# A change to a kernel

A Trainium2 kernel in raw Bass. Each change is traced through the code before it is run; then its result is given, and at the end why.

## The inputs

From the reference program:

~~~python
D_MODEL = 1024
BATCH = 1
SEQ = 256
DEPTH = 1
N_META = 16
GDN_HEADS = 8
GDN_DK = 128
GDN_DV = 128
CONV_WIDTH = 4
CHUNK = 64
ATT_HEADS = 8
ATT_KV_HEADS = 2
ATT_HD = 128
ATT_GROUP = ATT_HEADS // ATT_KV_HEADS
IDX_HEADS = 8
IDX_HD = 64
TOPK_MAX = 256
Q_BLOCK = 128
ROPE_THETA = 10000.0
D_FF = 4 * D_MODEL
EPS = 1e-6
GDN_QK_W = GDN_HEADS * GDN_DK
GDN_V_W = GDN_HEADS * GDN_DV
ATT_Q_W = ATT_HEADS * ATT_HD
ATT_KV_W = ATT_KV_HEADS * ATT_HD
SPLITS = (GDN_QK_W, GDN_QK_W, GDN_V_W, GDN_V_W, GDN_HEADS, GDN_HEADS,
          ATT_Q_W, ATT_KV_W, ATT_KV_W, IDX_HEADS * IDX_HD, IDX_HD, IDX_HEADS,
          D_MODEL, D_MODEL)
N_IN = sum(SPLITS)
DEPTH_2 = 2
N_A_LAYERS = DEPTH_2 // 2
N_B_LAYERS = DEPTH_2 - N_A_LAYERS
RET_HEADS = 4
RET_QK_DIM = D_MODEL // RET_HEADS
RET_V_DIM = 2 * RET_QK_DIM
RET_CHUNK = 128
DIFF_HEAD_DIM = 64
DIFF_HEADS = D_MODEL // (2 * DIFF_HEAD_DIM)
D_FF_2 = ((8 * D_MODEL // 3 + 127) // 128) * 128
CONV_WIDTH_2 = 3
ROPE_BASE = 10000.0
def setup_inputs(seed=0):
    out = dict(first_inputs(seed))
    for name, value in second_inputs(seed + 1).items():
        if name != "x":
            out[name + "_2"] = value
    return out
def setup_inputs(seed=0):
    import zlib
    import numpy as np
    out = dict(_drawn_inputs(seed))
    spreads = {}
    factors = {'post_mlp_norm': 2.693,
     'a_norm_post_2': 4.49,
     'kv_norm_2': 5.011,
     'b_norm_pre_2': 7.735,
     'b_norm_post_2': 63.671,
     'b_subln_2': 58.531,
     'ffn_norm_pre_2': 2.99,
     'ffn_norm_post_2': 4.402,
     'ffn_conv_b_2': 3.004}
    for name, (base, spread) in spreads.items():
        noise = np.random.default_rng([zlib.crc32(name.encode()), seed]).standard_normal(out[name].shape)
        drawn = base * np.exp(spread * noise) if base else spread * noise
        out[name] = __import__('jax').numpy.asarray(drawn.astype(out[name].dtype))
    for name, factor in factors.items():
        out[name] = (out[name] * factor).astype(out[name].dtype)
    return out
~~~

## The kernel

This version passes the check below. Parts that the changes do not touch are left out, as marked.

~~~python
import math
from contextlib import ExitStack
import numpy as np
import concourse.bass as bass
from concourse import mybir
F32 = mybir.dt.float32
F32R = mybir.dt.float32r
ALU = mybir.AluOpType
ACT = mybir.ActivationFunctionType
AX = mybir.AxisListType
P = 128
D = 1024
KT = D // P
# ... lines 14 to 16 left out
SEQ = 256
# ... lines 18 to 30 left out
STREAM = [("small", 1), ("qkv", 12), ("iq", 2), ("av", 1), ("ak", 1), ("aq", 4), ("gb", 4), ("z", 4),
          ("ga", 4), ("wbd", 4), ("wbg", 4), ("wout", 4), ("up", 16), ("down", 16), ("rq", 4), ("rk", 4),
          ("rv", 8), ("rg", 8), ("ro", 8), ("fu0", 22), ("fd0", 12), ("dk", 4), ("dv", 4), ("dq", 4),
          ("do", 4), ("fu1", 22), ("fd1", 12)]
FIRST = {}
_at = 0
for _name, _count in STREAM:
    FIRST[_name] = _at
# ... lines 39 to 52 left out
          ("levels", 7 * 128), ("cosa", T1), ("sina", T1), ("cosi", T1), ("sini", T1), ("turna", 128),
          ("turni", 128), ("past", 2 * T1)]
CONST2 = [("rcos", SEQ), ("rsin", SEQ), ("decay", 4 * SEQ), ("past2", 2 * SEQ)]
CCOL = {}
_at = 0
for _name, _count in CONST1:
    CCOL[_name] = _at
    _at += _count
NC1 = _at
_at = 0
for _name, _count in CONST2:
    CCOL[_name] = _at
    _at += _count
NC2 = _at
NLEVEL = 7
# ... lines 68 to 73 stand in the diff
    def __init__(self, eng, sem):
        self.eng, self.sem, self.n = eng, sem, 0
    def link(self, ins):
        ins.then_inc(self.sem, 1)
        self.n = self.n + 1
        self.eng.wait_ge(self.sem, self.n)
def slots(eng, name, step, body=4, chain=None, links=0, lead=0):
    first, count = FIRST[name], dict(STREAM)[name]
    for j in range(lead):
        step(first + j, 0, j)
    loops = (count - lead) // body if count - lead >= 2 * body else 0
    if loops:
        before = chain.n if chain else 0
        with eng.Fori(0, loops) as it:
            if chain:
                chain.n = before + it * (links * body)
            for j in range(lead, lead + body):
                step(first + j, it, j)
        if chain:
            chain.n = before + loops * links * body
    for j in range(lead + loops * body, count):
        step(first + j, 0, j)
def program(nc, stream, params, const1, const2, x_in, y_out):
    ctx = ExitStack()
    with ctx:
# ... lines 99 to 101 left out
        def at(name, off, shape, dt=F32):
            return nc.alloc_sbuf_tensor_at(name, shape, dt, offset=base + off)
# ... lines 104 to 114 left out
        ones = nxt("ones", [P, P])
        eps = nxt("eps", [P, 2])
# ... lines 117 to 131 left out
        rstd = nxt("rstd", [P, T1])
        rcol = nxt("rcol", [P, 2])
        rhead = rstd[0:16]
# ... lines 135 to 139 left out
        B = HB + 8704
# ... lines 141 to 187 left out
        glo = at("glo", B + 100864, [P, 8, SEQ], F32R)
        merged = at("merged", B + 51712, [P, 8, SEQ])
        rt = at("rt", B + 82944, [P, 2, 2, SEQ])
        ut = at("ut", B + 87040, [P, 2, 2, SEQ])
        uhi = at("uhi", B + 17408, [P, 32, SEQ], F32R)
        ulo = at("ulo", B + 50176, [P, 32, SEQ], F32R)
        rq = at("rq", B + 17408, [P, 8, SEQ])
        rk = at("rk", B + 25600, [P, 8, SEQ])
        rv = at("rv", B + 33792, [P, 2, 2048])
        rg = at("rg", B + 50176, [P, 16, SEQ])
        rp = at("rp", B + 66560, [P, 4, 384])
        ro = at("ro", B + 72704, [P, 16, SEQ])
        rsq = at("rsq", B + 89088, [P, 2, 4, SEQ])
        rrn = at("rrn", B + 97280, [P, 2, SEQ])
        rt1 = at("rt1", B + 99328, [P, 2, SEQ])
        rt2 = at("rt2", B + 101376, [P, 2, SEQ])
        rcs = at("rcs", B + 103424, [P, 2, SEQ])
        rhi = at("rhi", B, [P, 16, SEQ], F32R)
        rlo = at("rlo", B + 17408, [P, 16, SEQ], F32R)
        fhi = at("fhi", B + 17408, [P, FT2, SEQ], F32R)
        flo = at("flo", B + 39936, [P, FT2, SEQ], F32R)
        ft = at("ft", B + 62464, [P, 2, 2, SEQ])
        fy = at("fy", B + 70656, [P, 2, 2, SEQ])
        fs = at("fs", B + 66560, [P, 2, SEQ])
        fu = at("fu", B + 68608, [P, 2, SEQ])
        x2hi = at("x2hi", B + 17408, [P, 8, SEQ], F32R)
        x2lo = at("x2lo", B + 25600, [P, 8, SEQ], F32R)
        dk = at("dk", B + 33792, [P, 8, SEQ])
        dq = at("dq", B + 41984, [P, 8, SEQ])
        dv = at("dv", B + 50176, [P, 2, 1024])
        lm2 = at("lm2", B + 58368, [P, 16, SEQ])
        am = at("am", B + 74752, [P, 8, SEQ])
        aT = at("aT", B + 84992, [P, 2, 2, P])
        lm2s = (at("lm2a", B + 100864, [P, 16, P]), lm2)
        ams = (at("ama", B + 109056, [P, 8, P]), am)
# ... lines 223 to 228 left out
        HEADS = {"ng": (og, gsq, ghi, glo), "nd": (do, dsq, dhi, dlo)}
        PS = [ctx.enter_context(nc.psum_tensor(f"lin{n}", [P, 2, 512], F32)) for n in range(2)]
        AUX = [ctx.enter_context(nc.psum_tensor(f"aux{n}", [P, 512], F32)) for n in range(4)]
        def sem(name):
            return ctx.enter_context(nc.semaphore(name))
# ... lines 234 to 236 left out
        slot_done = sem("slot_done")
        pair_free = [sem(f"pair_free{n}") for n in range(2)]
# ... lines 239 to 251 left out
        def S(name):
            if name not in named:
                named[name] = sem(name)
            return named[name]
# ... lines 256 to 270 left out
        def fill(name, it=0):
            bank, n, per = USE[name]
            if n > 1 or per:
                nc.tensor.wait_ge(aux_free[bank], n - 1 + it * per)
            return AUX[bank]
        def is_full(ins, name):
            ins.then_inc(aux_full[USE[name][0]], 1)
        def full(eng, name, it=0):
            bank, n, per = USE[name]
            eng.wait_ge(aux_full[bank], n + it * per)
            return AUX[bank]
        def is_free(ins, name):
            ins.then_inc(aux_free[USE[name][0]], 1)
# ... lines 284 to 312 left out
        for hh in range(16):
# ... lines 314 to 366 left out
        for hh in range(4):
            use(hh, f"rs{hh}")
        for hh in range(5):
# ... lines 370 to 394 left out
        def load_hi(s0, it):
            if s0 >= NSLOT:
                return
            nc.scalar.wait_ge(w_loaded[s0 % 4], 16 * (s0 // 4 + 1) + 16 * it)
            if s0 >= RAW_N:
                nc.scalar.wait_ge(slot_done, s0 - RAW_N + 1 + 4 * it)
            nc.scalar.copy(whi[:, s0 % 4], raw[:, s0 % 4]).then_inc(hi_ready, 1)
        def load_lo(s0, it):
            if s0 >= NSLOT:
                return
            nc.vector.wait_ge(hi_ready, s0 + 1 + 4 * it)
            nc.vector.tensor_tensor(wlo[:, s0 % 4], raw[:, s0 % 4], whi[:, s0 % 4].bitcast(F32),
                                    ALU.subtract).then_inc(lo_ready, 1)
        def slot_in(s0, it):
            nc.tensor.wait_ge(lo_ready, s0 + 1 + 4 * it)
        def pair_in(u0, it, per):
            if u0 >= 2:
                nc.tensor.wait_ge(pair_free[u0 % 2], u0 // 2 + it * per)
        def mm3(out, s0, kt, cols, hi, lo, start, stop, swap=False):
# ... lines 414 to 421 left out
        def feature_slot(s0, pair, hi, lo, tiles=(0, 1), kts=KT, k0=0, start=True, stop=True, ready=None,
                         sums=None):
            T = hi.shape[-1]
            for t in tiles:
                for kt in range(kts):
                    if ready and t == 0 and kt % 2 == 0:
                        nc.tensor.wait_ge(S(ready), kt // 2 + 1)
                        if sums and kt:
                            pe_sum_input(sums, kt // 2 - 1)
                    ins = mm3(PS[pair][:, t, 0:T], s0, kt, slice(t * P, t * P + P), hi[:, k0 + kt], lo[:, k0 + kt],
                              start and kt == 0, stop and kt == kts - 1)
                if sums and t == 0:
                    pe_sum_input(sums, 3)
            return ins
# ... lines 436 to 456 left out
        pair_first = {}
# ... lines 458 to 461 left out
        def pe_layer(name, hi, lo, body=4, lead=0, ready=None, norm=None, sums=None):
            def step(s0, it, j):
                u0 = pair_first[name] + j
                slot_in(s0, it)
                pair_in(u0, it, body // 2)
                feature_slot(s0, u0 % 2, hi, lo, ready=ready if j == 0 else None,
                             sums=sums if j == 0 else None).then_inc(slot_done, 1)
                if norm and j:
                    pe_sum_squares(norm, u0 - 1, j - 1)
            slots(nc.tensor, name, step, body, lead=lead)
        def pe_groups(name, hi, lo, group, kts_last, body, norm=None, ready=None):
            def step(s0, it, j):
# ... lines 474 to 486 left out
                ins.then_inc(slot_done, 1)
# ... lines 488 to 490 left out
        def pe_sum_squares(norm, u, g):
            b = fill("norm_" + norm) if g == 0 else AUX[USE["norm_" + norm][0]]
            nc.tensor.wait_ge(pair_free[u % 2], u // 2 + 1)
# ... lines 494 to 514 left out
        def bc(a, n):
            return a.unsqueeze(1).to_broadcast([a.shape[0], n, a.shape[1]])
        def wide(a, w):
            return a.rearrange("p (n w) -> p n w", w=w)
        def after(eng, name, it=0):
            bank, n, per = USE[name]
            eng.wait_ge(aux_free[bank], n + it * per)
        def pair_done(eng, u):
            eng.wait_ge(pair_free[u % 2], u // 2 + 1)
# ... lines 524 to 528 left out
        def _(sp):
# ... lines 530 to 537 left out
            with sp.Fori(1, NSLOT // 4) as it:
                for r in range(4):
                    sp.wait_ge(slot_done, it * 4 + (r - 3))
                    sp.dma_start(raw[:, r], stream[bass.ds(it * 4 + r, 1)].rearrange("o p k n -> (o p) k n")).then_inc(w_loaded[r], 16)
            for s in range(NSLOT // 4 * 4, NSLOT):
                sp.wait_ge(slot_done, s - 3)
# ... lines 544 to 547 left out
        def pool_body(pool, own):
# ... lines 549 to 572 left out
            for k in range(2):
                def tail(s0, it, j):
# ... lines 575 to 582 left out
                    nc.gpsimd.tensor_tensor(flo[:, bass.ds(j + 4 * it, 1)], fu[:, s0 % 2].unsqueeze(1),
                                            fhi[:, bass.ds(j + 4 * it, 1)].bitcast(F32), ALU.subtract).then_inc(S("f_lo"), 1)
                slots(pool, f"fu{k}", tail)
        def act_pre(act, name, hi, gain, after_h, until=0):
            if until:
                act.wait_ge(slot_done, until)
            for c in range(4):
# ... lines 590 to 594 left out
                nc.scalar.activation(sq[:, a, 0:SEQ], hx[:, a], ACT.Square).then_inc(S("sq_" + name), 1)
# ... lines 596 to 609 left out
        def act_high_mix(act):
            for c in range(4):
                act.wait_ge(S("xf_mix"), c + 1)
                a = slice(2 * c, 2 * c + 2)
                nc.scalar.copy(xhi[:, a], xf[:, a]).then_inc(S("xhi_mix"), 1)
        def act_layer_out(act, name, norm):
            group = GROUP.get(name, 1)
            for j in range(dict(STREAM)[name]):
                s = FIRST[name] + j
                act.wait_ge(slot_done, s + 1)
                if j % group == group - 1:
# ... lines 621 to 623 left out
                    nc.scalar.activation(sq[:, 2 * g:2 * g + 2, 0:SEQ], PS[u % 2][:, :, 0:SEQ], ACT.Square)\
                        .then_inc(pair_free[u % 2], 1)
# ... lines 626 to 628 left out
        def act_body(act, own):
            act.wait_ge(set_up, 1)
            for c in range(4):
# ... lines 632 to 634 left out
                nc.scalar.activation(sq[:, a], h[:, a], ACT.Square).then_inc(S("sq_mix"), 1)
# ... lines 636 to 640 left out
            act.wait_ge(slot_done, 1)
            nc.scalar.copy(ik[:], PS[0][:, 0, 0:T1])
            nc.scalar.copy(small[:, 0:2, :], wide(PS[0][:, 1, 0:64], 32)[:, :, 0:24])
            nc.scalar.copy(small[0:META, 2, :], PS[0][0:META, 1, 64:88]).then_inc(pair_free[0], 1)
            load_hi(3, 0)
            act.wait_ge(par_in, 16)
            def conv(s0, it, j):
                u0 = pair_first["qkv"] + j
                act.wait_ge(slot_done, s0 + 1 + 4 * it)
                for t in range(2):
                    col = (2 * j + t) * 4 + 3 + it * 32
                    ins = nc.scalar.activation(ctmp[:, u0 % 2, t], PS[u0 % 2][:, t, 0:T1], ACT.Copy,
                                               scale=pdyn("conv", col))
                ins.then_inc(S("conv_tap"), 1)
                load_hi(s0 + 3, it)
                act.wait_ge(pair_free[u0 % 2], u0 // 2 + 1 + 2 * it)
# ... lines 657 to 659 left out
            for name, dst in (("iq", iq[:]), ("av", av[:]), ("ak", ak[:]), ("aq", aq[:])):
                for j in range(dict(STREAM)[name]):
                    s = FIRST[name] + j
                    u = pair_first[name] + j
                    act.wait_ge(slot_done, s + 1)
                    if name == "av":
                        nc.scalar.copy(av[:, 0:2], PS[u % 2][:, :, 0:NCOL])
                        nc.scalar.copy(av[0:META, 2], PS[u % 2][0:META, 0, NCOL:2 * NCOL]).then_inc(pair_free[u % 2], 1)
                    elif name == "ak":
                        nc.scalar.copy(ak[:], PS[u % 2][:, :, 0:T1]).then_inc(pair_free[u % 2], 1)
                    else:
                        nc.scalar.copy(dst[:, 2 * j:2 * j + 2], PS[u % 2][:, :, META:T1]).then_inc(pair_free[u % 2], 1)
                    load_hi(s + 3, 0)
            gates = {"gb": (gbs, ACT.Sigmoid), "z": (zs, ACT.Silu), "ga": (gas, ACT.Sigmoid)}
            def gate_out(n):
# ... lines 675 to 677 left out
                act.wait_ge(slot_done, s + 1)
                nc.scalar.activation(dst[:, 2 * j:2 * j + 2], PS[u % 2][:, :, META:T1], func)\
                    .then_inc(pair_free[u % 2], 1)
# ... lines 681 to 731 left out
            for g in range(2):
                after(act, f"pv1_{g}")
                nc.scalar.copy(shi[:, 4 * g:4 * g + 4], yo[:, 4 * g:4 * g + 4]).then_inc(S("shi"), 1)
# ... lines 735 to 737 left out
            for name in ("wbg",):
                for j in range(4):
                    act.wait_ge(S("merged"), j + 1)
                    nc.scalar.copy(xhi[:, 2 * j:2 * j + 2, 0:SEQ], merged[:, 2 * j:2 * j + 2]).then_inc(S("mhi"), 1)
# ... lines 742 to 744 left out
            def up(s0, it, j):
                u0 = pair_first["up"] + j
                load_hi(s0 + 3, it)
                act.wait_ge(pair_free[u0 % 2], u0 // 2 + 1 + 2 * it)
# ... lines 749 to 755 left out
        def act_gdn(act, own):
            for w, dst in enumerate((sqq, sqk)):
                nc.scalar.activation(dst[:], qkv[:, 8 * w:8 * w + 8], ACT.Square).then_inc(S("l2sq"), 1)
# ... lines 759 to 766 left out
            nc.scalar.activation(gtmp[:, 1], gtmp[:, 1], ACT.Ln, bias=ones[:, 0:1]).then_inc(S("g_ln"), 1)
# ... lines 768 to 773 left out
            for s, probs in enumerate(PROBLEMS):
                n = len(probs)
                for g in range(seg(probs)):
# ... lines 777 to 780 left out
                    is_free(nc.scalar.activation(eg[:, 4 * g:4 * g + m], wide(AUX[USE[name][0]][:, 0:m * P], P), ACT.Exp),
# ... lines 782 to 784 left out
                for g in range(seg(probs)):
                    m = min(4, n - 4 * g)
                    b = full(act, f"vt{s}_{g}")
                    for q in range(m):
                        p_ = probs[4 * g + q]
                        ins = nc.scalar.activation(vbs[s][:, 4 * g + q], b[:, q * P:q * P + P], ACT.Copy,
                                                   scale=bcg[:, 0, p_:p_ + 1])
                    is_free(ins, f"vt{s}_{g}")
                if s == 0:
                    continue
                def level(kind, it=0):
                    for a, g in TOGETHER[s]:
                        m = min(4, len(PROBLEMS[a]) - 4 * g)
                        name = f"{kind}_x{a}_{g}"
                        b = full(act, name, it)
                        is_free(nc.scalar.copy(xss[a][:, 4 * g:4 * g + m], wide(b[:, 0:m * P], P)), name)
# ... lines 801 to 803 left out
                if s == 1:
                    b = full(act, "v0_0")
                    is_free(nc.scalar.copy(vn[:, 0:1], wide(b[:, 0:P], P)), "v0_0")
                for g in range(2):
                    b = full(act, f"v{s}_{g}")
                    is_free(nc.scalar.copy(vn[:, 4 * g:4 * g + 4], wide(b[:], P)), f"v{s}_{g}")
                for g in range(2):
                    b = full(act, f"o{s}_{g}")
                    is_free(nc.scalar.copy(og[:, 4 * g:4 * g + 4, (s - 1) * P:s * P], wide(b[:], P)), f"o{s}_{g}")
            head_norm_act(act, "ng")
        def act_head_root(act, name, heads, T, scale):
            b = full(act, name)
            is_free(nc.scalar.activation(rhead[0:heads, 0:T], b[0:heads, 0:T], ACT.Sqrt, scale=scale,
                                         bias=eps[0:heads, 0:1]), name)
        def head_norm_act(act, tag):
# ... lines 819 to 821 left out
            src, squares, hi, _ = HEADS[tag]
            nc.scalar.activation(squares[:], src[:], ACT.Square).then_inc(S(tag + "sq"), 1)
            act_head_root(act, tag + "sum", 8, SEQ, 1.0 / P)
            for n in range(4):
                act.wait_ge(S(tag + "f"), n + 1)
                a = slice(2 * n, 2 * n + 2)
                nc.scalar.copy(hi[:, a], src[:, a]).then_inc(S(tag + "hi"), 1)
        def act_second(act, own):
            act_pre(act, "ret", xhi, "a_pre", "h_postmlp")
            for name in ("rq", "rk"):
                for j in range(4):
                    s = FIRST[name] + j
                    act.wait_ge(slot_done, s + 1)
                    load_hi(s + 3, 0)
            act_token_scale(act, "ret")
            def values(s0, it, j):
                u0 = pair_first["rv"] + j
                act.wait_ge(slot_done, s0 + 1 + 4 * it)
                for c in range(2):
                    ins = nc.scalar.activation(rv[:, c, bass.ds(j * NCOL + 4 * NCOL * it, NCOL)],
                                               PS[u0 % 2][:, c, 0:NCOL], ACT.Copy, scale=rcol[:, c:c + 1])
# ... lines 843 to 874 stand in the diff
            for name in ("dk", "dv", "dq"):
                if name == "dv":
                    for kt in range(KT):
                        ins = nc.scalar.activation(x2hi[:, kt], hx[:, kt], ACT.Copy, scale=pcol("b_pre", kt))
                    ins.then_inc(S("x2hi"), 1)
                    act.wait_ge(S("lam"), 1)
                    nc.scalar.activation(lamt[:, 2:4], lamt[:, 0:2], ACT.Exp).then_inc(S("lam_exp"), 1)
                    act_token_scale(act, "diff")
                for j in range(4):
                    s, u = FIRST[name] + j, pair_first[name] + j
                    act.wait_ge(slot_done, s + 1)
                    if name == "dv":
                        for c in range(2):
                            ins = nc.scalar.activation(dv[:, c, j * NCOL:(j + 1) * NCOL], PS[u % 2][:, c, 0:NCOL],
                                                       ACT.Copy, scale=rcol[:, c:c + 1])
                        ins.then_inc(pair_free[u % 2], 1)
                    load_hi(s + 3, 0)
            for t in range(2):
                W = P + t * P
                for n in range(4):
                    act.wait_ge(S("rmax2"), 4 * t + n + 1)
                    for q in range(4 * n, 4 * n + 4):
                        ins = nc.scalar.activation(lm2s[t][:, q, 0:W], lm2s[t][:, q, 0:W], ACT.Exp,
                                                   bias=dmax[:, t, q:q + 1], accum_out=dsum[:, t, q:q + 1])
                    ins.then_inc(S("exp2"), 1)
            for t in range(2):
                W = P + t * P
                for hh in range(H1 + 1):
                    if hh < H1:
                        b = full(act, f"dt{t}_{hh}")
                        if hh >= 2 or t:
                            done = hh - 2 if hh >= 2 else hh + 6
                            if done % 4 == 3:
                                full(act, f"dp{t if hh >= 2 else t - 1}_{done // 4}")
                            else:
                                act.wait_ge(S("dp_mm"), pv_count(t if hh >= 2 else t - 1, done))
                        is_free(nc.scalar.copy(aT[:, hh % 2, 0:1 + t], wide(b[:, 0:W], P)), f"dt{t}_{hh}")
                    if hh % 4 == 0 and hh:
                        g = hh // 4 - 1
                        b = full(act, f"dp{t}_{g}")
                        is_free(nc.scalar.copy(do[:, 4 * g:4 * g + 4, t * P:t * P + P], wide(b[:], P)), f"dp{t}_{g}")
# ... lines 916 to 918 left out
        def act_ffn(act, own, k):
            act_pre(act, f"ffn{k}", xhi, f"f_pre{k}", ["h_postret", "h_postdiff"][k], FIRST[f"fu{k}"])
            def conv(s0, it, j):
                u0 = pair_first[f"fu{k}"] + j
                n0 = k * FT2 + j
                p = s0 % 2
                act.wait_ge(pair_free[u0 % 2], u0 // 2 + 1 + 2 * it)
                if n0 >= 2:
                    act.wait_ge(S("f_prod"), n0 - 1 + 4 * it)
                for t in range(2):
                    ins = nc.scalar.activation(ft[:, p, t], fy[:, p, t], ACT.Identity,
                                               scale=pdyn(f"f_conv{k}", (t * FT2 + j) * 3 + 2 + 12 * it),
                                               bias=pdyn(f"f_bias{k}", t * FT2 + j + 4 * it))
                ins.then_inc(S("f_tap"), 1)
                load_hi(s0 + 3, it)
# ... lines 934 to 936 left out
                nc.scalar.copy(fhi[:, bass.ds(j + 4 * it, 1)], fu[:, p].unsqueeze(1)).then_inc(S("f_hi"), 1)
            slots(act, f"fu{k}", conv)
            act_layer_out(act, f"fd{k}", f"postffn{k}")
        def dve_mix(dve, own):
            after(dve, "norm_mix")
            own.link(nc.vector.reciprocal(rstd[:], rstd[:]))
            def low(c):
                dve.wait_ge(S("xhi_mix"), c + 1)
                a = slice(2 * c, 2 * c + 2)
                nc.vector.tensor_tensor(xlo[:, a], xf[:, a], xhi[:, a].bitcast(F32), ALU.subtract)\
                    .then_inc(S("xlo_mix"), 1)
# ... lines 948 to 955 left out
        def dve_root(dve, name):
            after(dve, "norm_" + name)
            nc.vector.reciprocal(rcol[:], rcol[:]).then_inc(S("rcol_" + name), 1)
            full(dve, "rstd_" + name)
        def dve_post(dve, own, name, gain, layer, follow=None):
            dve_root(dve, name)
            b = AUX[USE["rstd_" + name][0]]
            def low(c):
                nxt_name, nxt_gain, lo, hi = follow
                dve.wait_ge(S("xhi_" + nxt_name), c + 1)
                for kt in (2 * c, 2 * c + 1):
                    ins = nc.vector.scalar_tensor_tensor(lo[:, kt, 0:SEQ], hx[:, kt], pcol(nxt_gain, kt),
                                                         hi[:, kt, 0:SEQ].bitcast(F32), ALU.mult, ALU.subtract)
                ins.then_inc(S("xlo_" + nxt_name), 1)
# ... lines 970 to 980 left out
            if follow:
                low(3)
                after(dve, "norm_" + follow[0])
                nc.vector.reciprocal(rstd[:, 0:SEQ], rstd[:, 0:SEQ]).then_inc(S("r_" + follow[0]), 1)
# ... lines 985 to 993 left out
        def dve_body(dve, own):
# ... lines 995 to 1000 left out
            def conv(s0, it, j):
# ... lines 1002 to 1012 left out
                ins.then_inc(pair_free[u0 % 2], 1)
# ... lines 1014 to 1017 left out
            todo = list(rotations())
# ... lines 1019 to 1077 left out
            for g in range(2):
                dve.wait_ge(S("shi"), g + 1)
                nc.vector.tensor_tensor(slo[:, 4 * g:4 * g + 4], yo[:, 4 * g:4 * g + 4],
                                        shi[:, 4 * g:4 * g + 4].bitcast(F32), ALU.subtract).then_inc(S("slo"), 1)
            dve.wait_ge(lo_ready, FIRST["wbd"] + 3)
            dve_gdn(dve, own)
            for j in range(4):
                s, u = FIRST["wbg"] + j, pair_first["wbg"] + j
                a = slice(2 * j, 2 * j + 2)
                dve.wait_ge(slot_done, s + 1)
                nc.vector.tensor_tensor(merged[:, a], PS[u % 2][:, :, 0:SEQ], gas[:, a], ALU.mult)\
                    .then_inc(pair_free[u % 2], 1)
# ... lines 1090 to 1097 left out
            def up(s0, it, j):
                u0 = pair_first["up"] + j
                p = u0 % 2
                dve.wait_ge(slot_done, s0 + 1 + 4 * it)
                if j >= 2:
                    dve.wait_ge(S("uhi"), j - 1 + 4 * it)
                nc.vector.scalar_tensor_tensor(rt[:, p], PS[p][:, :, 0:SEQ], 0.0, bc(rstd[:, 0:SEQ], 2), ALU.max,
                                               ALU.mult).then_inc(pair_free[p], 1)
                load_lo(s0 + 3, it)
                dve.wait_ge(pair_free[p], u0 // 2 + 1 + 2 * it)
# ... lines 1108 to 1116 left out
        def dve_gdn(dve, own):
            own.link(nc.vector.tensor_tensor(gtmp[:, 0], small[:, :, 8:16], bc(pcol("dtb", 0, 8), 3), ALU.add))
            nc.vector.tensor_scalar(top8[:, 0:1], ones[:, 0:1], 1.0, None, ALU.mult).then_inc(S("g_arg"), 1)
            def branch(j):
                s, u = FIRST["wbd"] + j, pair_first["wbd"] + j
                dve.wait_ge(slot_done, s + 1)
# ... lines 1123 to 1125 left out
                nc.vector.tensor_tensor(m1[:, 2 * j:2 * j + 2], PS[u % 2][:, :, 0:SEQ], gbs[:, 2 * j:2 * j + 2],
                                        ALU.mult).then_inc(pair_free[u % 2], 1)
# ... lines 1128 to 1135 left out
            nc.vector.reciprocal(rhead[:, 0:T1], rhead[:, 0:T1]).then_inc(S("l2r"), 1)
# ... lines 1137 to 1149 left out
            nc.vector.tensor_reduce(bcg[:, :, 16:17], wide(sel16[:], 8), AX.X, ALU.add).then_inc(S("bcg"), 1)
# ... lines 1151 to 1156 left out
            nc.vector.tensor_tensor(ktsc[:, 8:9], b[:, 28:29], gcum[:, 16:17], ALU.subtract).then_inc(S("ktsc"), 1)
# ... lines 1158 to 1165 left out
            for s, probs in enumerate(PROBLEMS):
# ... lines 1167 to 1245 left out
                for g in range(ng):
                    a = slice(4 * g, 4 * g + 4)
                    b = full(dve, f"r{s}_{g}")
                    after(dve, f"vt{s}_{g}")
                    is_free(nc.vector.tensor_tensor(vb[:, a], vb[:, a], wide(b[:], P), ALU.subtract), f"r{s}_{g}")
                if s == 1:
                    for g in range(2):
                        b = full(dve, f"s{s}_{g}")
                        full(dve, f"o{s}_{g}")
# ... lines 1255 to 1258 left out
                        is_free(ins, f"s{s}_{g}")
            dve_head_norm(dve, own, "ng", "gdn")
        def dve_head_norm(dve, own, tag, gain):
            x, _, hi, lo = HEADS[tag]
            after(dve, tag + "sum")
            nc.vector.reciprocal(rhead[0:8, 0:SEQ], rhead[0:8, 0:SEQ]).then_inc(S(tag + "r"), 1)
            for n in range(4):
                a = slice(2 * n, 2 * n + 2)
                b = full(dve, f"{tag}{n}")
                is_free(nc.vector.scalar_tensor_tensor(x[:, a], x[:, a], pcol(gain), wide(b[:], SEQ), ALU.mult, ALU.mult),
                        f"{tag}{n}")
                after(dve, f"{tag}{n}")
# ... lines 1271 to 1275 left out
            for n in range(4):
                a = slice(2 * n, 2 * n + 2)
                dve.wait_ge(S(tag + "hi"), n + 1)
                nc.vector.tensor_tensor(lo[:, a], x[:, a], hi[:, a].bitcast(F32), ALU.subtract)\
                    .then_inc(S(tag + "lo"), 1)
# ... lines 1281 to 1293 left out
        def dve_second(dve, own):
            dve.wait_ge(c2_in, 16)
            nc.vector.tensor_tensor(rcs[:, 0], cst("rcos", t=c2), rstd[:, 0:SEQ], ALU.mult)
            own.link(nc.vector.tensor_tensor(rcs[:, 1], cst("rsin", t=c2), rstd[:, 0:SEQ], ALU.mult))
            cos, sin = rcs[:, 0], rcs[:, 1]
            for name, dst in (("rq", rq), ("rk", rk)):
                for j in range(4):
                    s, u = FIRST[name] + j, pair_first[name] + j
                    dve.wait_ge(slot_done, s + 1)
                    x = PS[u % 2][:, :, 0:SEQ]
                    nc.vector.tensor_tensor(rt1[:], x, bc(cos, 2), ALU.mult)
                    nc.vector.tensor_tensor(rt2[:], x, bc(sin, 2), ALU.mult).then_inc(pair_free[u % 2], 1)
                    pair_done(dve, u)
                    nc.vector.tensor_tensor(dst[:, 2 * j], rt1[:, 0], rt2[:, 1], ALU.subtract)
                    own.link(nc.vector.tensor_tensor(dst[:, 2 * j + 1], rt1[:, 1], rt2[:, 0], ALU.add))
                    load_lo(s + 3, 0)
            nc.vector.tensor_scalar(top8[:, 0:1], ones[:, 0:1], 1.0, None, ALU.mult).then_inc(S("rqk"), 1)
            dve_idle_layer("rv")
            for hh in range(4):
                b = full(dve, f"rs{hh}")
# ... lines 1314 to 1339 stand in the diff
            for name, dst in (("dk", dk), ("dv", None), ("dq", dq)):
                if name == "dv":
                    dve.wait_ge(S("x2hi"), 1)
                    for kt in range(KT):
                        ins = nc.vector.scalar_tensor_tensor(x2lo[:, kt], hx[:, kt], pcol("b_pre", kt), x2hi[:, kt].bitcast(F32),
                                                             ALU.mult, ALU.subtract)
                    ins.then_inc(S("x2lo"), 1)
                    for n in range(2):
                        own.link(nc.vector.tensor_tensor(am[:, n, 0:64], pcol("lam", 128 * n, 64), pcol("lam", 128 * n + 64, 64),
                                                         ALU.mult))
                    nc.vector.tensor_reduce(lamt[:, 0:2].unsqueeze(2), am[:, 0:2, 0:64], AX.X, ALU.add).then_inc(S("lam"), 1)
                    dve.wait_ge(S("lam_exp"), 1)
                    own.link(nc.vector.scalar_tensor_tensor(lamt[:, 4:5], lamt[:, 2:3], LAMBDA_INIT, lamt[:, 3:4], ALU.add,
                                                            ALU.subtract))
                for j in range(4):
                    s, u = FIRST[name] + j, pair_first[name] + j
                    if dst is not None:
                        dve.wait_ge(slot_done, s + 1)
                        nc.vector.tensor_tensor(dst[:, 2 * j:2 * j + 2], PS[u % 2][:, :, 0:SEQ], bc(rstd[:, 0:SEQ], 2),
                                                ALU.mult).then_inc(pair_free[u % 2], 1)
                    load_lo(s + 3, 0)
            for t in range(2):
                W = P + t * P
                past = cst("past2", t=c2, lo=t * SEQ, n=W)
                for n in range(4):
                    for c in range(2):
                        name = f"ds{t}_{n}_{c}"
                        b = full(dve, name)
                        is_free(nc.vector.scalar_tensor_tensor(lm2s[t][:, 4 * n + c:4 * n + c + 3:2, 0:W],
                                                               wide(b[:], SEQ)[:, :, 0:W], 64 ** -0.5, bc(past, 2),
                                                               ALU.mult, ALU.add), name)
                    for c in range(2):
                        after(dve, f"ds{t}_{n}_{c}")
                    nc.vector.tensor_reduce(dmax[:, t, 4 * n:4 * n + 4].unsqueeze(2), lm2s[t][:, 4 * n:4 * n + 4, 0:W],
                                            AX.X, ALU.max, negate=True).then_inc(S("rmax2"), 1)
            for t in range(2):
                W = P + t * P
                for n in range(4):
                    dve.wait_ge(S("exp2"), 4 * t + n + 1)
                    own.link(nc.vector.reciprocal(dinv[:, t, 4 * n:4 * n + 4], dsum[:, t, 4 * n:4 * n + 4]))
                    own.link(nc.vector.tensor_scalar(dinv2[:, t, 2 * n:2 * n + 2], dinv[:, t, 4 * n + 1:4 * n + 4:2],
# ... lines 1381 to 1384 left out
                    own.link(ins)
                    for hh in (2 * n, 2 * n + 1):
                        nc.vector.scalar_tensor_tensor(ams[t][:, hh, 0:W], lm2s[t][:, 2 * hh, 0:W],
                                                       dinv[:, t, 2 * hh:2 * hh + 1], lm2s[t][:, 2 * hh + 1, 0:W],
                                                       ALU.mult, ALU.subtract).then_inc(S("am"), 1)
# ... lines 1390 to 1393 left out
        def dve_ffn(dve, own, k, follow=None):
            def conv(s0, it, j):
                u0 = pair_first[f"fu{k}"] + j
                p = s0 % 2
                dve.wait_ge(slot_done, s0 + 1 + 4 * it)
                nc.vector.tensor_tensor(fy[:, p], PS[u0 % 2][:, :, 0:SEQ], bc(rstd[:, 0:SEQ], 2), ALU.mult)\
                    .then_inc(pair_free[u0 % 2], 1)
                load_lo(s0 + 2, it)
# ... lines 1402 to 1434 left out
        def pe_body(pe):
# ... lines 1436 to 1442 left out
            ins.then_inc(slot_done, 1)
            pe_layer("qkv", xhi, xlo, lead=4)
            pe.wait_ge(c1_in, 16)
            todo = list(rotations())
            for step in PROJECT:
                if isinstance(step, tuple):
# ... lines 1449 to 1458 left out
                    ins.then_inc(slot_done, 1)
# ... lines 1460 to 1474 left out
            def gate_slot(n):
# ... lines 1476 to 1479 left out
                feature_slot(s, u % 2, xhi, xlo).then_inc(slot_done, 1)
# ... lines 1481 to 1545 left out
        def pe_gdn(pe):
            def branch(j):
# ... lines 1548 to 1550 left out
                feature_slot(s, u % 2, shi, slo).then_inc(slot_done, 1)
# ... lines 1552 to 1576 left out
            for s, probs in enumerate(PROBLEMS):
# ... lines 1578 to 1680 left out
                for g in range(2):
                    after(pe, f"last_y{s}_{2 * g}")
                    after(pe, f"last_y{s}_{2 * g + 1}")
                    after(pe, f"r{s}_{g}")
                    b = fill(f"v{s}_{g}")
# ... lines 1686 to 1689 left out
                    is_full(ins, f"v{s}_{g}")
                for g in range(2):
                    after(pe, f"v{s}_{g}")
                    b = fill(f"o{s}_{g}")
# ... lines 1694 to 1697 left out
                    is_full(ins, f"o{s}_{g}")
                    if s < 2:
                        b = fill(f"s{s}_{g}")
# ... lines 1701 to 1703 left out
                        is_full(ins, f"s{s}_{g}")
            pe_head_norm(pe, "ng")
        def pe_head_sums(pe, name, parts, T, heads):
            b = fill(name)
# ... lines 1708 to 1715 left out
            is_full(ins, name)
        def pe_head_norm(pe, tag):
            pe_head_sums(pe, tag + "sum", ((HEADS[tag][1], tag + "sq", 1),), SEQ, 8)
            pe.wait_ge(S(tag + "r"), 1)
            for n in range(4):
                b = fill(f"{tag}{n}")
# ... lines 1722 to 1725 left out
                is_full(ins, f"{tag}{n}")
        def pe_tokens(pe, name, hi, lo):
            def step(s0, it, j):
                u0 = pair_first[name] + j
                slot_in(s0, it)
                pair_in(u0, it, 2)
                for c in range(2):
                    ins = token_slot(s0, PS[u0 % 2][:, c, 0:NCOL], hi, lo, slice(0, NCOL), P, c * P)
                ins.then_inc(slot_done, 1)
            slots(pe, name, step)
        def pe_second(pe):
            x_hi, x_lo = xhi[:, :, 0:SEQ], xlo[:, :, 0:SEQ]
            pe_layer("rq", x_hi, x_lo, ready="xlo_ret", sums="ret")
            pe_layer("rk", x_hi, x_lo)
            pe_token_scale(pe, "ret")
            pe_tokens(pe, "rv", x_hi, x_lo)
            pe.wait_ge(S("rqk"), 1)
            for hh in range(4):
                b = fill(f"rs{hh}")
                for e in range(2):
                    nc.tensor.matmul(b[:, 0:SEQ], rk[:, 2 * hh + e, 0:P], rq[:, 2 * hh + e], start=e == 0, stop=e == 1)
                for e in range(2):
# ... lines 1748 to 1776 stand in the diff
            pe_layer("dk", x_hi, x_lo, ready="xlo_diff", sums="diff")
            pe_token_scale(pe, "diff")
            pe_tokens(pe, "dv", x_hi, x_lo)
            pe.wait_ge(S("x2lo"), 1)
            pe_layer("dq", x2hi, x2lo)
            pair_done(pe, pair_first["dq"] + 2)
            pair_done(pe, pair_first["dq"] + 3)
            for t in range(2):
                W = P + t * P
                for n in range(4):
                    for c in range(2):
                        b = fill(f"ds{t}_{n}_{c}")
                        r = slice(64 * c, 64 * c + 64)
                        for q in range(2):
                            ins = nc.tensor.matmul(b[:, q * SEQ:q * SEQ + W], dq[r, 2 * n + q, t * P:t * P + P],
                                                   dk[r, 2 * n + q, 0:W], start=True, stop=True)
                        is_full(ins, f"ds{t}_{n}_{c}")
            for t in range(2):
                for hh in range(H1 + 1):
                    if hh < H1:
                        pe.wait_ge(S("am"), t * H1 + hh + 1)
                        b = fill(f"dt{t}_{hh}")
                        for c in range(1 + t):
                            ins = nc.tensor.transpose(b[:, c * P:c * P + P], ams[t][:, hh, c * P:c * P + P], ident)
                        is_full(ins, f"dt{t}_{hh}")
                    if hh:
                        g = hh - 1
                        after(pe, f"dt{t}_{g}")
                        name = f"dp{t}_{g // 4}"
                        b = fill(name) if g % 4 == 0 else AUX[USE[name][0]]
# ... lines 1807 to 1809 left out
                        if g % 4 == 3:
                            is_full(ins, name)
# ... lines 1812 to 1814 left out
            pe_layer("do", dhi, dlo, ready="ndlo", norm="postdiff")
            pe_post(pe, "postdiff", "do")
            pe_ffn(pe, 1)
        def pe_ffn(pe, k):
            pe_layer(f"fu{k}", xhi[:, :, 0:SEQ], xlo[:, :, 0:SEQ], lead=2, ready=f"xlo_ffn{k}",
# ... lines 1820 to 1824 left out
        def _(pool):
            own = Chain(pool, pool_own)
            nc.gpsimd.memset(ones[:], 1.0)
            nc.gpsimd.memset(eps[:, 0:1], EPS)
            nc.gpsimd.memset(eps[:, 1:2], P * EPS)
# ... lines 1830 to 1851 left out
def constants():
# ... lines 1853 to 1855 left out
    up = i[:, None] <= i[None, :]
# ... lines 1857 to 1865 left out
    for tag, dim in (("a", 128), ("i", 64)):
# ... lines 1867 to 1870 left out
        for m in range(P):
            lo = m % dim < dim // 2
# ... lines 1873 to 1888 left out
    at = np.cumsum([0, 1024, 1024, 1024, 1024, 8, 8, 1024, 256, 256, 512, 64, 8, 1024, 1024])
# ... lines 1890 to 1937 left out
~~~

## The check

Each version is built for the chip and then run in the instruction-level simulator with its race detector on. The run must end, and the outputs must be finite and agree with the reference within bounds. A version can fail by a data race, a semaphore race, a deadlock, NaN or inf, wrong values, a read of memory that it has not written, or a refusal by the build. The simulator fills memory that was never written with NaN and refuses most reads of bytes that still belong to an earlier tile.

## Change 1, to the kernel above

~~~diff
--- before.py
+++ after.py
@@ -68,6 +68,11 @@
 SUMS = 508
 PROJECT = [("iq", 0), ("iq", 1), 0, ("av", 0), 1, 2, ("ak", 0), ("aq", 0), 3, 4, ("aq", 1), 5, ("aq", 2), 6, ("aq", 3), 7,
            ("gb", 0), 8]
+RETENTION = [("gate", 0), ("gate", 1), ("product", 0), ("readout", 0), ("gate", 2), ("product", 1), ("readout", 1),
+             ("gate", 3), ("squares", 0), ("root", 0), ("product", 2), ("readout", 2), ("gate", 4), ("finish", 0),
+             ("squares", 1), ("root", 1), ("product", 3), ("readout", 3), ("high", 0), ("gate", 5), ("finish", 1),
+             ("low", 0), ("squares", 2), ("root", 2), ("high", 1), ("gate", 6), ("finish", 2), ("low", 1),
+             ("squares", 3), ("root", 3), ("high", 2), ("gate", 7), ("finish", 3), ("low", 2), ("high", 3), ("low", 3)]
 GATE_SLOTS = [(name, j) for name in ("gb", "z", "ga") for j in range(4)]
 CHUNKS = [(META, P), (META + P, P), (0, META)]
 class Chain:
@@ -843,32 +848,34 @@
                 ins.then_inc(pair_free[u0 % 2], 1)
                 load_hi(s0 + 3, it)
             slots(act, "rv", values)
-            def gate(s0, it, j):
-                u0 = pair_first["rg"] + j
-                load_hi(s0 + 3, it)
-                act.wait_ge(pair_free[u0 % 2], u0 // 2 + 1 + 2 * it)
-                g = rg[:, bass.ds(2 * j + 8 * it, 2)]
+            def gate(j):
+                s, u = FIRST["rg"] + j, pair_first["rg"] + j
+                load_hi(s + 3, 0)
+                pair_done(act, u)
+                g = rg[:, 2 * j:2 * j + 2]
                 nc.scalar.activation(g, g, ACT.Silu).then_inc(S("rg"), 1)
-            slots(act, "rg", gate)
-            for hh in range(6):
-                if hh < 4:
-                    if hh >= 2:
-                        full(act, f"rn{hh - 2}")
-                    for e in range(2):
-                        b = full(act, f"ro{hh}_{e}")
-                        nc.scalar.copy(ro[:, 4 * hh + 2 * e:4 * hh + 2 * e + 2], wide(b[:], SEQ))
-                        is_free(nc.scalar.activation(rsq[:, hh % 2, 2 * e:2 * e + 2], wide(b[:], SEQ), ACT.Square),
-                                f"ro{hh}_{e}")
-                if 1 <= hh <= 4:
-                    b = full(act, f"rn{hh - 1}")
-                    if hh >= 3:
-                        act.wait_ge(S("ro_done"), hh - 2)
-                    is_free(nc.scalar.activation(rrn[:, (hh - 1) % 2], b[:, 0:SEQ], ACT.Sqrt, scale=1.0 / 512,
-                                                 bias=eps[:, 0:1]), f"rn{hh - 1}")
+            def readout(hh):
                 if hh >= 2:
-                    a = slice(4 * hh - 8, 4 * hh - 4)
+                    full(act, f"rn{hh - 2}")
+                for e in range(2):
+                    b = full(act, f"ro{hh}_{e}")
+                    nc.scalar.copy(ro[:, 4 * hh + 2 * e:4 * hh + 2 * e + 2], wide(b[:], SEQ))
+                    is_free(nc.scalar.activation(rsq[:, hh % 2, 2 * e:2 * e + 2], wide(b[:], SEQ), ACT.Square),
+                            f"ro{hh}_{e}")
+            def root(hh):
+                b = full(act, f"rn{hh}")
+                if hh >= 2:
                     act.wait_ge(S("ro_done"), hh - 1)
-                    nc.scalar.copy(rhi[:, a], ro[:, a]).then_inc(S("rhi"), 1)
+                is_free(nc.scalar.activation(rrn[:, hh % 2], b[:, 0:SEQ], ACT.Sqrt, scale=1.0 / 512, bias=eps[:, 0:1]),
+                        f"rn{hh}")
+            def high(hh):
+                a = slice(4 * hh, 4 * hh + 4)
+                act.wait_ge(S("ro_done"), hh + 1)
+                nc.scalar.copy(rhi[:, a], ro[:, a]).then_inc(S("rhi"), 1)
+            todo = {"gate": gate, "readout": readout, "root": root, "high": high}
+            for name, n in RETENTION:
+                if name in todo:
+                    todo[name](n)
             act_layer_out(act, "ro", "postret")
             act_ffn(act, own, 0)
             act_pre(act, "diff", xhi, "kv", "h_postffn0")
@@ -1314,26 +1321,28 @@
                 dec = cst("decay", t=c2, lo=hh * SEQ, n=SEQ)
                 nc.vector.tensor_tensor(rp[:, hh, 0:SEQ], b[:, 0:SEQ], dec, ALU.mult)
                 is_free(nc.vector.tensor_tensor(rp[:, hh, SEQ:384], b[:, SEQ:384], dec[:, 0:P], ALU.mult), f"rs{hh}")
-            def gate(s0, it, j):
-                u0 = pair_first["rg"] + j
-                dve.wait_ge(slot_done, s0 + 1 + 4 * it)
-                nc.vector.tensor_tensor(rg[:, bass.ds(2 * j + 8 * it, 2)], PS[u0 % 2][:, :, 0:SEQ],
-                                        bc(rstd[:, 0:SEQ], 2), ALU.mult).then_inc(pair_free[u0 % 2], 1)
-                load_lo(s0 + 3, it)
-            slots(dve, "rg", gate)
-            dve.wait_ge(S("rg"), 8)
-            for hh in range(5):
-                if hh < 4:
-                    a = slice(4 * hh, 4 * hh + 4)
-                    after(dve, f"rn{hh}")
-                    own.link(nc.vector.reciprocal(rrn[:, hh % 2], rrn[:, hh % 2]))
-                    own.link(nc.vector.tensor_tensor(ro[:, a], ro[:, a], bc(rrn[:, hh % 2], 4), ALU.mult))
-                    nc.vector.tensor_tensor(ro[:, a], ro[:, a], rg[:, a], ALU.mult).then_inc(S("ro_done"), 1)
-                if hh:
-                    a = slice(4 * hh - 4, 4 * hh)
-                    dve.wait_ge(S("rhi"), hh)
-                    nc.vector.tensor_tensor(rlo[:, a], ro[:, a], rhi[:, a].bitcast(F32), ALU.subtract)\
-                        .then_inc(S("rlo"), 1)
+            def gate(j):
+                s, u = FIRST["rg"] + j, pair_first["rg"] + j
+                dve.wait_ge(slot_done, s + 1)
+                nc.vector.tensor_tensor(rg[:, 2 * j:2 * j + 2], PS[u % 2][:, :, 0:SEQ], bc(rstd[:, 0:SEQ], 2),
+                                        ALU.mult).then_inc(pair_free[u % 2], 1)
+                load_lo(s + 3, 0)
+            def finish(hh):
+                a = slice(4 * hh, 4 * hh + 4)
+                after(dve, f"rn{hh}")
+                own.link(nc.vector.reciprocal(rrn[:, hh % 2], rrn[:, hh % 2]))
+                own.link(nc.vector.tensor_tensor(ro[:, a], ro[:, a], bc(rrn[:, hh % 2], 4), ALU.mult))
+                dve.wait_ge(S("rg"), 2 * hh + 2)
+                nc.vector.tensor_tensor(ro[:, a], ro[:, a], rg[:, a], ALU.mult).then_inc(S("ro_done"), 1)
+            def low(hh):
+                a = slice(4 * hh, 4 * hh + 4)
+                dve.wait_ge(S("rhi"), hh + 1)
+                nc.vector.tensor_tensor(rlo[:, a], ro[:, a], rhi[:, a].bitcast(F32), ALU.subtract)\
+                    .then_inc(S("rlo"), 1)
+            todo = {"gate": gate, "finish": finish, "low": low}
+            for name, n in RETENTION:
+                if name in todo:
+                    todo[name](n)
             dve_idle_layer("ro")
             dve_post(dve, own, "postret", "a_post", "ro", ("ffn0", "f_pre0", xlo, xhi))
             dve_ffn(dve, own, 0, ("diff", "kv", xlo, xhi))
@@ -1748,29 +1757,36 @@
                     ins = nc.tensor.matmul(b[:, SEQ:384], rk[:, 2 * hh + e, P:SEQ], rq[:, 2 * hh + e, P:SEQ],
                                            start=e == 0, stop=e == 1)
                 is_full(ins, f"rs{hh}")
-            pe_layer("rg", x_hi, x_lo)
             pair_done(pe, pair_first["rv"] + 6)
             pair_done(pe, pair_first["rv"] + 7)
-            for hh in range(5):
-                if hh < 4:
-                    after(pe, f"rs{hh}")
-                    for e in range(2):
-                        b = fill(f"ro{hh}_{e}")
-                        for q in range(2):
-                            a = slice((4 * hh + 2 * e + q) * P, (4 * hh + 2 * e + q + 1) * P)
-                            lo = slice(q * SEQ, q * SEQ + P)
-                            up = slice(q * SEQ + P, (q + 1) * SEQ)
-                            nc.tensor.matmul(b[:, lo], rv[:, 0, a], rp[:, hh, 0:P], start=True, stop=True)
-                            nc.tensor.matmul(b[:, up], rv[:, 0, a], rp[:, hh, P:SEQ], start=True, stop=False)
-                            ins = nc.tensor.matmul(b[:, up], rv[:, 1, a], rp[:, hh, SEQ:384], start=False, stop=True)
-                        is_full(ins, f"ro{hh}_{e}")
-                if hh:
-                    after(pe, f"ro{hh - 1}_0")
-                    after(pe, f"ro{hh - 1}_1")
-                    b = fill(f"rn{hh - 1}")
-                    for e in range(4):
-                        ins = nc.tensor.matmul(b[:, 0:SEQ], ones[:], rsq[:, (hh - 1) % 2, e], start=e == 0, stop=e == 3)
-                    is_full(ins, f"rn{hh - 1}")
+            def gate(j):
+                s, u = FIRST["rg"] + j, pair_first["rg"] + j
+                slot_in(s, 0)
+                pair_in(u, 0, 0)
+                feature_slot(s, u % 2, x_hi, x_lo).then_inc(slot_done, 1)
+            def product(hh):
+                after(pe, f"rs{hh}")
+                for e in range(2):
+                    b = fill(f"ro{hh}_{e}")
+                    for q in range(2):
+                        a = slice((4 * hh + 2 * e + q) * P, (4 * hh + 2 * e + q + 1) * P)
+                        lo = slice(q * SEQ, q * SEQ + P)
+                        up = slice(q * SEQ + P, (q + 1) * SEQ)
+                        nc.tensor.matmul(b[:, lo], rv[:, 0, a], rp[:, hh, 0:P], start=True, stop=True)
+                        nc.tensor.matmul(b[:, up], rv[:, 0, a], rp[:, hh, P:SEQ], start=True, stop=False)
+                        ins = nc.tensor.matmul(b[:, up], rv[:, 1, a], rp[:, hh, SEQ:384], start=False, stop=True)
+                    is_full(ins, f"ro{hh}_{e}")
+            def squares(hh):
+                after(pe, f"ro{hh}_0")
+                after(pe, f"ro{hh}_1")
+                b = fill(f"rn{hh}")
+                for e in range(4):
+                    ins = nc.tensor.matmul(b[:, 0:SEQ], ones[:], rsq[:, hh % 2, e], start=e == 0, stop=e == 3)
+                is_full(ins, f"rn{hh}")
+            todo = {"gate": gate, "product": product, "squares": squares}
+            for name, n in RETENTION:
+                if name in todo:
+                    todo[name](n)
             pe_groups("ro", rhi, rlo, 2, KT, 8, norm="postret", ready=("rlo", [2, 4]))
             pe_post(pe, "postret", "ro")
             pe_ffn(pe, 0)
~~~

### Trace

1. The diff, in order:
   - Module level: a new list `RETENTION` of 36 steps over gate, product, readout, squares, root, finish, high and low.
   - ACT: `gate` is unrolled (no `slots` loop). It touches `rg`, `pair_free`, `hi_ready`. `readout`, `root` and `high` become functions touching `ro`, `rsq`, `rrn`, `rhi`, the aux banks, `ro_done`, `rhi`.
   - DVE: `gate` is unrolled. `finish` and `low` touch `rrn`, `ro`, `rg`, `rlo`. The single `wait_ge(S("rg"), 8)` becomes `2 * hh + 2`.
   - PE: `pe_layer("rg")` is split into eight `gate(j)`, interleaved with `product` and `squares`. The `rv` pair waits move ahead of the gates.

2. Aux bank order. The bank table is left out, so only its order of use can be compared. Old PE order: product 0, product 1, squares 0, product 2, squares 1, product 3, squares 2, squares 3. Filtering `RETENTION` gives the same sequence. The fill counts therefore meet the same releases. ACT takes readout 0, 1, root 0, readout 2, root 1, readout 3, root 2, root 3, also as before.

3. Do the engines wait in a circle?
   - DVE `finish(0)` stands after gate 4 and needs `rn0` freed by ACT `root(0)`. ACT reaches that after gate 3 and readout 1.
   - `root(0)` needs PE `squares(0)`, which needs both `ro0` banks freed by readout 0. PE reaches it after gate 3.
   - ACT `high(0)` waits `ro_done` >= 1, from `finish(0)`. DVE has passed gate 4 by then, and that needs PE gate 4, which comes after product 2.
   - ACT `root(2)` waits `ro_done` >= 1, already produced. `root(3)` needs 2, from `finish(1)`, which follows DVE gate 5.
   - Weights: DVE gate j runs `load_lo(s + 3)`. PE gate 5 needs the slot loaded at gate 2 and gate 7 the one from gate 4; both precede. No circle appears.

4. Pair counts. `pair_in(u, 0, 0)` asks `pair_free[u % 2]` >= u // 2, the releases of all earlier same-parity uses. DVE releases u, and ACT's `pair_done` asks u // 2 + 1. Gate 0, a middle gate and gate 7 all follow the layer's own counting. This closes.

5. Is `rg` ready for `finish`? Head hh multiplies `rg[:, 4*hh:4*hh+4]`, which gates 2*hh and 2*hh+1 write. `wait_ge(S("rg"), 2 * hh + 2)` gives 2, 4, 6, 8, and one queue increments it in order. Head 0 needs gates 0 and 1, head 3 needs gates 6 and 7. This closes.

6. `rsq`, `rrn`, `rlo`. Readout 2 overwrites `rsq` buffer 0 after `full(act, "rn0")`, when PE has read it. Root 2 overwrites `rrn` buffer 0 after `ro_done` 1. `rlo` starts at B + 17408, over `rq` and `rk`. Their last readers are the `rs` matmuls, which DVE awaited through `full(dve, f"rs{hh}")` before reaching `low`. These close.

7. `rhi` is [P, 16, 256] at B, four bytes each: B to B + 16384. What else lives there? Formerly nothing could write `rhi` before the whole `rg` layer ended, because DVE waited for `rg` >= 8 before the first `ro_done`. That wait is now 2 for head 0. The gates still read `x_hi = xhi[:, :, 0:SEQ]` and `xlo`. Where do those two lie? Their allocation is left out.

8. A byte bound on that place. With T1 = META + SEQ = 272, `xhi` and `xlo` of eight tiles take 8 * 272 * 4 = 8704 bytes each, 17408 together.
   - Weights: a slot is 8 * 256 * 4 = 8192 bytes. `raw`, `whi` and `wlo` are each indexed modulo 4, so 32768 each, and 3 * 32768 = 98304 if none of them shares bytes with another.
   - B is HB + 8704, another 8704 below B.
   - Above B, `ama` ends at B + 109056 + 4096 = 113152.
   - The sum is then 220160. The Trainium skill's SBUF page gives 224 KiB, 229376 bytes, active per partition, so in that case at most 9216 remain even with no scratch reserved. The pair needs 17408 and could then not both lie outside this range.
   - Inside it, the retention buffers occupy 17408 to 105472 without a gap (`rq`, `rk`, `rv`, `rg`, `rp`, `ro`, `rsq`, `rrn`, `rt1`, `rt2`, `rcs`). The hole B to B + 17408 is exactly the pair's size, and `uhi`, `rq`, `fhi` and `x2hi` all begin right after it.
   - The printed lines thus point to `xhi` at B and `xlo` at B + 8704, with `rhi` laid over them as storage dead after `rg`. Were the pair over `ro` or `rsq` instead, the earlier readouts would strike it just the same.

9. Follow `high(0)`. ACT runs `nc.scalar.copy(rhi[:, a], ro[:, a])` with a = 0:4, bytes B to B + 4096. A tile of `xhi` is 1088 bytes, so this covers its tiles 0 to 3, the last in part. ACT issues it before its own gate 5.
   - PE gate 5 stands after product 3 and waits only on `lo_ready` and `pair_free`. Its slot was loaded at DVE gate 2 and its pair was released by DVE gate 3. Neither depends on `high(0)`.
   - In the other direction `high(0)` depends on `ro_done` 1, hence DVE gate 4 and PE gate 4, and not on PE gate 5.
   - So PE reads `xhi` tiles 0 to 3 in gate 5 while ACT may write the same bytes, with no wait either way. Gates 6 and 7 still need the old `xhi` as well, and `high(1)` and `high(2)` widen the damage.

10. Does a wait inside gate 5 close this after all? `slot_in` covers weight slots and `feature_slot` gets no `ready`. The `rhi` semaphore is awaited only by DVE `low`. Nothing closes it. The Trainium skill's overview says engines run in parallel and meet only through semaphores.

11. Weighing. Counts, bank order and progress hold. The ACT write into `rhi` against the PE reads of `xhi` is unordered on every schedule, so a race detector should report it before wrong gate values reach an output. Wrong values rank second, since later gates would multiply overwritten activations. The remaining doubt is the unprinted offset of `xhi`. The forecast is a data race.

Verdict before the run: it fails with a data race (chance of passing: 7 in 100).

### Result

The version failed with a data race.

~~~text
RaceCondition: Single-core race (core 0)
WRITE(rhi_141) without proper synchronization with prior op READ(xhi_75) which is PE instruction #5651, but this WRITE is only synchronized with PE instructions through #5624.
Prior Instruction I-9512 :  PE Matmult out=[dt.float32@lin0_set+512:[[1024, 128], [1, 256]]] in=[dt.float32r@xhi_75_set:[[2176, 128], [1, 256]], dt.float32r@wlo_50_set+4224:[[8192, 128], [1, 128]]] start_tensor_calc=False stop_tensor_calc=False tile_size=(128, 128) tile_position=(0, 0) 
Current Instruction I-1511 : ACT TensorCopy wait:S[ro_done]>=1 out=[dt.float32r@rhi_141_set:[[4096, 128], [1, 1024]]] in=[dt.float32@ro_135_set:[[4096, 128], [1, 1024]]]  update:S[rhi]++1
~~~

## Trying a fix

Step 9 found it: ACT I-1511, `high(0)` after `ro_done` >= 1, writes `rhi_141` over `xhi_75`, which PE #5651 (I-9512) reads; the write is ordered only through #5624. Every `high` must follow ACT's gate 7, whose `pair_done` covers all PE gate reads; `low` must move too, or DVE blocks gate 6.

~~~diff
--- before.py
+++ after.py
@@ -71,7 +71,8 @@
 RETENTION = [("gate", 0), ("gate", 1), ("product", 0), ("readout", 0), ("gate", 2), ("product", 1), ("readout", 1),
              ("gate", 3), ("squares", 0), ("root", 0), ("product", 2), ("readout", 2), ("gate", 4), ("finish", 0),
-             ("squares", 1), ("root", 1), ("product", 3), ("readout", 3), ("high", 0), ("gate", 5), ("finish", 1),
-             ("low", 0), ("squares", 2), ("root", 2), ("high", 1), ("gate", 6), ("finish", 2), ("low", 1),
-             ("squares", 3), ("root", 3), ("high", 2), ("gate", 7), ("finish", 3), ("low", 2), ("high", 3), ("low", 3)]
+             ("squares", 1), ("root", 1), ("product", 3), ("readout", 3), ("gate", 5), ("finish", 1),
+             ("squares", 2), ("root", 2), ("gate", 6), ("finish", 2), ("squares", 3), ("root", 3), ("gate", 7),
+             ("high", 0), ("finish", 3), ("low", 0), ("high", 1), ("low", 1), ("high", 2), ("low", 2),
+             ("high", 3), ("low", 3)]
 GATE_SLOTS = [(name, j) for name in ("gb", "z", "ga") for j in range(4)]
 CHUNKS = [(META, P), (META + P, P), (0, META)]
~~~

ACT's gate 7 waits for a `pair_free` release that DVE gives only after `slot_done` for PE gate 7, so all `xhi` and `xlo` reads precede `high(0)`. DVE reaches `finish(3)` without waiting for any `rhi`, so no circle appears; `root(2)` and `root(3)` still find `ro_done` 1 and 2. PE's order and every count stay. The remaining risk is another early write into storage whose offset is left out, hidden by this race; a pass is likely. Chance of passing: 88 in 100.

The patched version passed the check.

The run confirms that the race is gone; the patched version was not run on a chip. It is a cure: all eight gates' reads now come before the first `high`. It gives up the overlap of `high` and `low` with gates 5 to 7 and keeps that of `product`, `readout`, `squares`, `root` and `finish`. The cause's "must follow ACT's gate 7" is too strong: a place for `rhi` over dead storage would also separate them.

## Why change 1 failed

A buffer laid over a layer's input may be written only after that layer's last read of the shared bytes. Before the change, ACT ran all of `slots(act, "rg", gate)` before any copy into `rhi`, PE ran all of `pe_layer("rg")` before the first product, and DVE's `dve.wait_ge(S("rg"), 8)` stood before the first `ro_done`; each of the three gave that order. `RETENTION` and `2 * hh + 2` took all three away, and the patch gives back the first. A chip could be harmed: the Trainium skill's overview calls unsynchronised access to the same memory a real hazard. Gates 5 to 7 could multiply overwritten activations (not run).

The trace in hindsight. The forecast was right. Step 9 decided it: it set PE gate 5 against `high(0)`, the pair in the message. Recounted: the retention buffers run from 17408 to 105472; 4096 / 1088 is 3.76, so tiles 0 to 3.

Step 7 names only the DVE wait for the old order; the patch passes with `2 * hh + 2` kept, so the lower wait did not by itself make the race. Steps 7 and 8 rested on the left-out allocation of `xhi`, placed by a byte sum. The message settles that `rhi`'s first 4096 bytes overlap `xhi`, and its partition stride of 2176 elements is 8 * 272, as assumed. That `xlo` lies at `B + 8704` is still not shown by the message. Step 11's second-ranked wrong values did not appear, since the race was reported first; in the patched version the overlap in bytes remains, but the gates' reads are ordered before the writes.

To carry over. When a change interleaves a layer with work that used to follow it, list every buffer laid over that layer's inputs and check which wait or queue order now separates the layer's last reads from the first overlaying write.
